# A change to a kernel

A Trainium2 kernel in raw Bass. Each change is traced through the code before it is run; then its result is given, and at the end why.

## The inputs

From the reference program:

~~~python
D_MODEL = 1024
BATCH = 1
SEQ = 256
DEPTH = 4
GRID_W = 64
CTX_LEN = 256
N_MIXERS = 3
N_A = (DEPTH + 2) // 3
N_B = (DEPTH + 1) // 3
N_C = DEPTH // 3
D_FF = 2816
FFN_CONV = 3
A_HEADS = 16
A_KV_HEADS = 4
A_HEAD_DIM = 64
A_WINDOW = 128
A_BLOCK = 128
ROPE_BASE = 10000.0
B_HEADS = 8
B_HEAD_DIM = 128
B_CONV = 3
B_CHUNK = 64
C_HEADS = 4
C_KEY_DIM = 128
C_VAL_DIM = 256
C_GATE_RANK = 16
C_GATE_TAU = 16.0
C_CHUNK = 64
NORM_EPS = 1e-5
DN_ALPHA = (2 * DEPTH) ** 0.25
DN_BETA = (8 * DEPTH) ** -0.25
kernel_name = 'hybrid_interleaved_swa_gdn_gla_prefix_dit'
~~~

The reference program's inputs, by name, type and shape:

~~~text
x: float32 [1, 256, 1024]
c: float32 [1, 1024]
ctx: float32 [1, 256, 1024]
c_ctx: float32 [1024]
ada_w: float32 [4, 1024, 6144]
ada_b: float32 [4, 6144]
ln_g: float32 [4, 2, 1024]
ln_b: float32 [4, 2, 1024]
ffn_w_up: float32 [4, 1024, 5632]
ffn_conv_w: float32 [4, 3, 2816]
ffn_conv_b: float32 [4, 2816]
ffn_w_down: float32 [4, 2816, 1024]
attn_w_qkv: float32 [2, 1024, 1536]
attn_sink: float32 [2, 16]
attn_w_o: float32 [2, 1024, 1024]
gdn_w_in: float32 [1, 1024, 4128]
gdn_conv_w: float32 [1, 3, 3072]
gdn_a_log: float32 [1, 2, 8]
gdn_dt_bias: float32 [1, 2, 8]
gdn_norm_w: float32 [1, 128]
gdn_w_o: float32 [1, 1024, 1024]
gla_w_in: float32 [1, 1024, 3104]
gla_w_gate2: float32 [1, 2, 16, 512]
gla_gate_b: float32 [1, 2, 512]
gla_norm_w: float32 [1, 256]
gla_w_o: float32 [1, 1024, 1024]
~~~

## The kernel

This version passes the check below. Parts that the changes do not touch are left out, as marked.

~~~python
from contextlib import ExitStack, contextmanager
import numpy as np
import concourse.bass as bass
from concourse import mybir
ALU = mybir.AluOpType
ACT = mybir.ActivationFunctionType
AX = mybir.AxisListType
F32 = mybir.dt.float32
F32R = mybir.dt.float32r
U8 = mybir.dt.uint8
P = 128
D = 1024
# ... lines 13 to 103 left out
class Engine:
    def __init__(self, eng, own, gate):
        self.eng, self.own, self.gate = eng, own, gate
# ... lines 107 to 110 left out
    def next(self, sem, n=1):
        self.skip(sem, n)
        v = self.at[sem.name]
        return v if self.turn is None else v + self.turn[0] * self.turn[1][sem.name]
# ... lines 115 to 117 left out
    def count(self):
        return self.next(self.own, 0)
    def stand(self):
        if self.turn is not None:
            self.eng.sem_inc(self.gate, 1)
# ... lines 123 to 125 left out
        before = dict(self.at)
# ... lines 127 to 134 left out
def build(nc, a, out):
    with ExitStack() as ctx:
# ... lines 137 to 312 left out
        z_done = sem("block_inverses_ready")
# ... lines 314 to 378 left out
        own = {e: sem(f"{e}_step") for e in ("sp", "act", "pe", "dve", "pool")}
# ... lines 380 to 640 left out
        def _(eng):
# ... lines 642 to 654 left out
                    for s in seqs(l):
                        eng.activation(u32[:, t % 2, half(s)], x[:, t, half(s)], ACT.Identity,
                                                bias=aff[:, l_aff, 2 * w + 1, t, s:s + 1],
                                                scale=aff[:, l_aff, 2 * w, t, s:s + 1]).then_inc(act.own, act.step())
                    eng.wait_ge(act.own, act.count())
                    eng.activation(u_hi[:, t, S], u32[:, t % 2, S], ACT.Copy).then_inc(uhi_ready, 1)
                    if ada_layer is not None and t in (0, 4, 5):
                        eng.wait_ge(ada_done, act.next(ada_done))
                        load_ada(ada_layer, 1 if t == 0 else t - 4, ADA_N if t == 0 else 2 * ADA_N)
            first_u = [0]
            def upper(s, first=3):
                for q, n in ((2, first), (3, 1)):
                    eng.wait_ge(w_done, act.next(w_done, n))
                    act.stand()
                    if q == 2:
                        eng.wait_ge(w_loaded[s], act.next(w_loaded[s], 16))
                        act.stand()
                    eng.activation(w_hi[:, q, :], w_raw[:, s, q * PIECE:(q + 1) * PIECE], ACT.Copy).then_inc(w_round, 1)
            def attention(l):
                slot, T = l // 3, toks(l)
                qts = range(T.start // P, TT)
                Q = unit_of_up - 10
                if last(l):
                    for n in range(Q + 1):
                        act.skip(w_loaded[n % 2], 16)
                for n in range(5):
                    if last(l) and n < 3:
                        upper((Q + n + 1) % 2)
                    else:
                        eng.wait_ge(w_done, act.next(w_done, 4))
                    for m in range(2):
                        b = bank[(n % 2) * 2 + m]
                        dst, S = (aq[:, 2 * n + m, T], T) if n < 4 else (ak[:, m, :], slice(0, TOK))
                        eng.activation(dst, b[:, S], ACT.Copy).then_inc(q_copied, 1)
                act.skip(w_done, 4)
                eng.wait_ge(rope_done, act.next(rope_done, 10))
                for gi in range(A_KV):
                    for r in (0, 64):
                        ins = eng.activation(akd[r:r + 64, gi, :], ak[64 * (gi % 2):64 * (gi % 2) + 64, gi // 2, :], ACT.Copy)
                        if (gi, r) == (A_KV - 1, 64):
                            ins.then_inc(kd_ready, 1)
                pairs = [(t, qt) for t in range(KT) for qt in qts]
                keys = lambda qt: TT if qt >= 2 else 2
                pv0 = act.next(pv_done, 0)
                for i in range(len(pairs) + 4):
                    if 0 <= i - 2 < len(pairs):
                        j = i - 2
                        NK = keys(pairs[j][1]) * P
                        if j >= 3:
                            eng.wait_ge(pv_done, pv0 + (j - 3) // 2 + 1)
                        for m in range(2):
                            eng.wait_ge(pt_ready, act.next(pt_ready))
                            eng.activation(apt[:, j % 3, m, 0:NK], bank[4 + m][:, 0:NK], ACT.Copy).then_inc(pts_ready, 1)
                    if i < len(pairs):
                        NK = keys(pairs[i][1]) * P
                        es = ast[:, 2, i % 4, :]
                        eng.wait_ge(nm_ready, act.next(nm_ready))
                        eng.activation(es, es, ACT.Exp).then_inc(act.own, act.step())
                        for m in range(2):
                            ins = eng.activation(ap_[:, i % 3, m, 0:NK], bank[2 * (i % 2) + m][:, 0:NK], ACT.Exp, scale=A_SCALE,
                                                 bias=ast[:, 1, i % 4, m:m + 1], accum_out=ast[:, 3, i % 4, m:m + 1])
                        ins.then_inc(exp_done, 1)
                    if i >= 5 and i % 2 == 1:
                        e = (i - 5) // 2
                        t, q = pairs[2 * e]
                        eng.wait_ge(pv_done, pv0 + e + 1)
                        eng.activation(u_hi[:, t, q * P:(q + 2) * P], bank[6][:, 0:256], ACT.Copy).then_inc(oh_ready, 1)
                act.skip(pv_done, len(pairs) // 2)
            def tail_hi():
                eng.wait_ge(tail_loaded, act.next(tail_loaded, 16))
                eng.activation(tw_hi[:], tw[:], ACT.Copy).then_inc(tail_h, 1)
            def delta_net():
                tail_hi()
                for p in range(17):
                    if p < 16:
                        eng.wait_ge(w_done, act.next(w_done, 4))
                    if p < 16 and not 8 <= p < 12:
                        if p in (5, 6, 7, 12):
                            eng.wait_ge(hv_ready, act.next(hv_ready, 2))
                        for m in range(2):
                            j = 2 * PROJ[p] + m
                            eng.activation(bc[:, m, :], bank[(p % 2) * 2 + m][:], ACT.Identity,
                                           scale=vec[:, GDNCW(1) + j:GDNCW(1) + j + 1]).then_inc(conv_c, 1)
                        if p == 13:
                            eng.wait_ge(z_done, act.next(z_done))
                        for m in range(2):
                            j = 2 * PROJ[p] + m
                            eng.wait_ge(conv_done, act.next(conv_done))
                            ins = eng.activation((bq, bk, bo)[j // 8][:, j % 8, :], bc[:, m, :], ACT.Silu)
                            if j < 16:
                                ins.then_inc(act.own, act.step())
                            else:
                                ins.then_inc(hv_ready, 1)
                    if 8 <= p < 12:
                        for m in range(2):
                            eng.activation(bg[:, 2 * (p - 8) + m, :], bank[(p % 2) * 2 + m][:], ACT.Silu).then_inc(gate_done, 1)
                    if 1 <= p <= 4 or p >= 13:
                        eng.wait_ge(ss_ready, act.next(ss_ready))
                        eng.activation(srow[:], bank[4][:, 0:P], ACT.Sqrt, bias=con[:, K_COL + 1:K_COL + 2]).then_inc(rt_ready, 1)
                    if p < 4 or 12 <= p < 16:
                        eng.wait_ge(act.own, act.count())
                        for m in range(2):
                            j = 2 * PROJ[p] + m
                            eng.activation(bsq[:, m, :], (bq, bk)[j // 8][:, j % 8, :], ACT.Square).then_inc(sq_h, 1)
                    if p == 1:
                        eng.wait_ge(sm_a, act.next(sm_a))
                        eng.activation(b_e[:], b_ax[:], ACT.Exp, scale=-1.0).then_inc(act.own, act.step())
                        eng.activation(gdp[:, 0, :], gdp[:, 0, :], ACT.Exp).then_inc(act.own, act.step())
                        eng.wait_ge(act.own, act.count())
                        eng.activation(b_ln[:], b_e[:], ACT.Ln, bias=1.0).then_inc(act.own, act.step())
                        eng.activation(b_beta[:], b_beta[:], ACT.Sigmoid).then_inc(sm_b, 1)
                    if p == 4:
                        eng.wait_ge(sm_a, act.next(sm_a, 2))
                        eng.activation(b_negc[:], b_ngc[:], ACT.Exp, scale=-1.0).then_inc(act.own, act.step())
                        eng.activation(b_kd[:], b_kd[:], ACT.Exp).then_inc(act.own, act.step())
                        eng.activation(b_egl[:], bank[6][:, 64:128].rearrange("p (t h) -> p t h", t=TT), ACT.Exp).then_inc(sm_b, 1)
                    if p == 5:
                        for d in range(2):
                            eng.wait_ge(zd_ready, act.next(zd_ready))
                            eng.activation(zN[d][:, 0:1024], zN[d][:, 0:1024], ACT.Exp).then_inc(ze_ready, 1)
                    if p == 6:
                        eng.wait_ge(kk32_ready, act.next(kk32_ready))
                        for m in range(2):
                            eng.activation(kkc[:, :, 16 * m:16 * m + 16].rearrange("p c t -> p t c"),
                                           bank[4 + m][:].rearrange("p (t c) -> p t c", c=32), ACT.Copy).then_inc(kkc_ready, 1)
                eng.wait_ge(sm_a, 6)
                eng.wait_ge(st_zero, act.next(st_zero))
                for s in range(TT):
                    for hg in range(2):
                        first = (s, hg) == (0, 0)
                        for d in range(2):
                            TTm = bt[d][4]
                            th = 8 * (s if d == 0 else s ^ 1) + 4 * hg
                            if first:
                                eng.wait_ge(zt_ready, act.next(zt_ready))
                            else:
                                eng.wait_ge(ty_ready, act.next(ty_ready))
                            for g in range(4):
                                R = slice(32 * g, 32 * g + 32)
                                turn = lambda t: t[R, :, th:th + 4].rearrange("p c t -> p t c")
                                ins = eng.activation(TTm[R, :, R], turn(bTT32[d]), ACT.Copy)
                                if g // 2 == d:
                                    ins = eng.activation(bT[R, :, R], turn(bT32[d]), ACT.Copy)
                            ins.then_inc(diag_ready, 1)
                        for d in range(2):
                            Dm, E = bt[d][0:2]
                            if (s, hg) == (TT - 1, 1):
                                eng.wait_ge(od_ready, 14)
                            elif not first:
                                eng.wait_ge(s_done, act.next(s_done))
                            eng.wait_ge(dm_ready, act.next(dm_ready))
                            eng.activation(Dm[:], Dm[:], ACT.Exp).then_inc(dt_ready, 1)
                            eng.activation(E[:].rearrange("p a b -> p (a b)"), bank[3 * d][:], ACT.Exp).then_inc(e_ready, 1)
                        for d in range(2):
                            Am = bt[d][5]
                            eng.wait_ge(a_ready, act.next(a_ready))
                            for q in range(2):
                                S, T = slice(64 * q + 32 * d, 64 * q + 32 * d + 32), slice(64 * q + 32 - 32 * d, 64 * q + 64 - 32 * d)
                                ins = eng.activation(Am[T, :, S], quad(bank[3 * d][T, :])[:, :, S], ACT.Copy)
                            ins.then_inc(am_ready, 1)
                        for d in range(2):
                            Am = bt[d][5]
                            S, T = slice(64 * d, 64 * d + 64), slice(64 - 64 * d, 128 - 64 * d)
                            eng.wait_ge(a_ready, act.next(a_ready))
                            eng.activation(Am[T, :, S], quad(bank[3 * d][T, :])[:, :, S], ACT.Copy).then_inc(am_ready, 1)
                eng.wait_ge(ty_ready, act.next(ty_ready, 2))
                eng.wait_ge(bo_ready, 16)
# ... lines 822 to 1030 left out
        def _(eng):
# ... lines 1032 to 1051 left out
            def tile_unit(hi, lo, banks, T, between, shared):
                for m in range(2):
# ... lines 1054 to 1063 left out
                    if m == 1:
                        eng.wait_ge(tile_done, pe.next(tile_done, 2))
                        eng.sem_inc(w_done, 4)
# ... lines 1067 to 1152 left out
            def head_finish(heads):
# ... lines 1154 to 1160 left out
                eng.sem_inc(ss_ready, 1)
# ... lines 1162 to 1524 left out
            for l in range(LAYERS):
# ... lines 1526 to 1656 left out
                eng.sem_inc(w_done, 4)
# ... lines 1658 to 1668 left out
        def _(eng):
# ... lines 1670 to 1673 left out
            def modulation(l, parts=range(6), add=True, by_block=False):
# ... lines 1675 to 1703 left out
                eng.sem_inc(mod_ready, 1)
            def modulation_first(h):
# ... lines 1706 to 1712 left out
                eng.sem_inc(mod_ready if h else mod_first, 1)
# ... lines 1714 to 1847 left out
            def z_level(d, stage):
                N, U = (t[d][:, 0:1024].rearrange("p (i j) -> p i j", j=32) for t in (zN, zT))
                a, b = (slice(0, 16), slice(16, 32)) if d == 0 else (slice(16, 32), slice(0, 16))
                if stage == 0:
                    eng.wait_ge(dve.own, dve.count())
                    eng.tensor_copy(N[:, b, b], U[:, b, b].rearrange("p j i -> p i j")).then_inc(dve.own, dve.step())
                for i in range(0, 16, 4):
                    if stage == 0:
                        z_product(N[:, a, b], N[:, b, a], U[:, a, a], i)
                    else:
                        z_product(U[:, a, b], N[:, b, b], N[:, a, b], i)
# ... lines 1859 to 1892 left out
                    for d in range(2):
                        z_row(d, i if d == 0 else 15 - i)
                    for d in range(2):
                        z_sum(d, i if d == 0 else 15 - i)
            def small_columns(part):
                raw = bank[6][:, 0:128].rearrange("p (t n) -> p t n", t=TT)
                v4 = lambda t: t.rearrange("p (t h) -> p t h", t=TT)
                if part == 0:
                    eng.wait_ge(tail_done, dve.next(tail_done))
                    eng.tensor_copy(btz[:], bank[7][0:B_TAIL, :]).then_inc(tz_ready, 1)
                if part == 1:
                    eng.wait_ge(raw_ready, dve.next(raw_ready))
                    dt = gdp[:, 1, :].unsqueeze(1).to_broadcast([P, TT, H2])
                    eng.tensor_tensor(b_x[:], raw[:, :, H2:], dt, ALU.add).then_inc(dve.own, dve.step())
                    eng.tensor_copy(b_beta[:], raw[:, :, 0:H2]).then_inc(dve.own, dve.step())
                    eng.wait_ge(dve.own, dve.count())
                    eng.scalar_tensor_tensor(b_ax[:], b_x[:], -1.0, b_x[:], ALU.mult, ALU.max).then_inc(sm_a, 1)
                if part == 2:
                    eng.wait_ge(sm_b, dve.next(sm_b))
                    eng.scalar_tensor_tensor(b_g[:], b_x[:], 0.0, b_ln[:], ALU.max, ALU.add).then_inc(dve.own, dve.step())
                    eng.wait_ge(dve.own, dve.count())
                    ea = gdp[:, 0, :].unsqueeze(1).to_broadcast([P, TT, H2])
                    eng.tensor_tensor(b_g[:], b_g[:], ea, ALU.mult).then_inc(dve.own, dve.step())
                    eng.wait_ge(dve.own, dve.count())
                    eng.tensor_scalar(b_g[:], b_g[:], -1.0, None, ALU.mult).then_inc(sm_a, 1)
                    eng.tensor_scalar(b_nbeta[:], b_beta[:], -1.0, None, ALU.mult).then_inc(dve.own, dve.step())
                if part == 3:
                    eng.wait_ge(gc_ready, dve.next(gc_ready))
                    eng.tensor_scalar(b_ngc[:], v4(bank[6][:, 0:64]), -1.0, None, ALU.mult).then_inc(dve.own, dve.step())
                    eng.wait_ge(dve.own, dve.count())
                    eng.tensor_tensor(b_kd[:], v4(bank[6][:, 64:128]), b_ngc[:], ALU.add).then_inc(sm_a, 1)
                if part == 4:
                    eng.wait_ge(sm_b, dve.next(sm_b))
                    eng.tensor_scalar(b_negc[:], b_negc[:], -1.0, None, ALU.mult).then_inc(sm_a, 3)
                    dve.skip(sm_a, 6)
            def root_inverted():
                eng.wait_ge(rt_ready, dve.next(rt_ready))
                eng.reciprocal(srow[:], srow[:]).then_inc(hf_ready, 1)
            def heads_scaled(p):
                for m in range(2):
                    j = 2 * PROJ[p] + m
                    h = (bq, bk)[j // 8][:, j % 8, :]
                    eng.wait_ge(hw_ready, dve.next(hw_ready))
                    eng.scalar_tensor_tensor(h, h, B_HD ** -0.5 if j < 8 else 1.0, bank[5 + 2 * m][:], ALU.mult, ALU.mult).then_inc(hn_ready, 1)
            def values_copied(n):
                for m in range(2):
                    eng.wait_ge(tr_ready, dve.next(tr_ready))
                    eng.tensor_copy(bv[:, :, 2 * n + m, :], bank[6 + m][:].rearrange("p (t n) -> p t n", t=TT)).then_inc(tr_used, 1)
            def delta_net():
                tail_low()
                for p in range(18):
                    if p < 16 and not 8 <= p < 12:
                        for m in range(2):
                            j = 2 * PROJ[p] + m
                            eng.wait_ge(conv_c, dve.next(conv_c))
                            conv(bc[:, m, :], bank[(p % 2) * 2 + m][:], vec[:, GDNCW(0) + j:GDNCW(0) + j + 1],
                                 vec[:, GDNCW(2) + j:GDNCW(2) + j + 1], (0, 1))
                    if 1 <= p <= 4 or 13 <= p <= 16:
                        root_inverted()
                    if 2 <= p <= 5 or p >= 14:
                        heads_scaled(p - 2)
                    if p <= 2:
                        small_columns(p)
                    if p in (4, 5):
                        small_columns(p - 1)
                    if p == 5:
                        z_decays()
                    if p == 6:
                        z_weights()
                        values_copied(0)
                        z_factors()
                        z_rows(1, 8)
                    if p == 7:
                        values_copied(1)
                        z_rows(8, 12)
                    if p == 8:
                        z_rows(12, 16)
                    if p == 9:
                        values_copied(2)
                        z_level(0, 0)
# ... lines 1973 to 1980 stand in the diff
                        eng.wait_ge(dve.own, dve.count())
                        eng.transpose(flat(bT32[0]), zT[0][:, 0:1024]).then_inc(z_done, 1)
                    if p == 15:
                        eng.transpose(bTT32[0][:], turned(0)).then_inc(dve.own, dve.step())
                        eng.wait_ge(dve.own, dve.count())
                        eng.wait_ge(z_done, dve.next(z_done))
                        eng.transpose(flat(bT32[1]), zT[1][:, 0:1024]).then_inc(zt_ready, 1)
                        eng.transpose(bTT32[1][:], turned(1)).then_inc(zt_ready, 1)
                eng.memset(bS[:], 0.0).then_inc(st_upd, 1)
                dve.skip(w_done, 64)
                for s in range(TT):
                    for hg in range(2):
                        hs = slice(hg * 4, hg * 4 + 4)
                        tls = (s, s ^ 1)
                        C = lambda b: slice(b * P, (b + 1) * P)
                        col = lambda d, b: d * B_HEADS + hg * 4 + b
                        four = lambda t, d: t[:, tls[d], col(d, 0):col(d, 0) + 4].unsqueeze(2).to_broadcast([P, 4, P])
                        for d in range(2):
                            Dm = bt[d][0]
                            eng.wait_ge(gb_ready, dve.next(gb_ready))
                            for b in range(4):
                                c = col(d, b)
                                ins = eng.tensor_scalar(Dm[:, b, :], bank[3 * d][:, C(b)], b_ngc[:, tls[d], c:c + 1], 0.0, ALU.add, ALU.min)
                            ins.then_inc(dm_ready, 1)
                        for d in range(2):
                            Dm, NLm = bt[d][0], bt[d][3]
                            eng.wait_ge(dt_ready, dve.next(dt_ready))
                            eng.wait_ge(kk_ready, dve.next(kk_ready))
                            for b in range(4):
                                c = col(d, b)
                                ins = eng.scalar_tensor_tensor(NLm[:, b, :], Dm[:, b, :], b_nbeta[:, tls[d], c:c + 1],
                                                               bank[3 * d + 1][:, C(b)], ALU.mult, ALU.mult)
                            ins.then_inc(nl_ready, 1)
                        for d in range(2):
                            AT = bt[d][2]
                            eng.wait_ge(pat_ready, dve.next(pat_ready))
                            eng.wait_ge(kq_ready, dve.next(kq_ready))
                            eng.tensor_tensor(AT[:], AT[:], quad(bank[3 * d + 2][:]), ALU.mult).then_inc(at_ready, 1)
                        for d in range(2):
                            TTm = bt[d][4]
                            eng.wait_ge(b_ready, dve.next(b_ready))
                            i, o = slice(96 * d, 96 * d + 32), slice(32 + 32 * d, 64 + 32 * d)
                            eng.tensor_copy(bT[o, :, i], quad(bank[3 * d + 1][o, :])[:, :, i])
                            for q in range(2):
                                i, o = slice(64 * q + 32 * d, 64 * q + 32 * d + 32), slice(64 * q + 32 - 32 * d, 64 * q + 64 - 32 * d)
                                ins = eng.tensor_copy(TTm[i, :, o], quad(bank[3 * d + 2][i, :])[:, :, o])
                            ins.then_inc(t_ready, 1)
                        for d in range(2):
                            Dm = bt[d][0]
                            eng.wait_ge(ks_ready, dve.next(ks_ready))
                            if d == 0:
                                eng.wait_ge(nl_ready, dve.next(nl_ready, 2))
                            for b in range(4):
                                c = col(d, b)
                                ins = eng.scalar_tensor_tensor(Dm[:, b, :], bank[6 + d][:, C(b)], b_negc[:, tls[d], c:c + 1],
                                                               bv[:, tls[d], hg * 4 + b, :], ALU.mult, ALU.add)
                            ins.then_inc(y_ready, 1)
                        for d in range(2):
                            TTm = bt[d][4]
                            i, o = slice(64 * d, 64 * d + 64), slice(64 - 64 * d, 128 - 64 * d)
                            eng.wait_ge(b_ready, dve.next(b_ready))
                            eng.tensor_copy(TTm[i, :, o], quad(bank[3 * d + 2][i, :])[:, :, o]).then_inc(t_ready, 1)
                        for d in range(2 if s < TT - 1 else 0):
                            eng.wait_ge(tr_ready, dve.next(tr_ready))
                            eng.tensor_tensor(bt[d][3][:], quad(bank[3 * d + 1][:]), four(b_kd, d), ALU.mult).then_inc(kdm_ready, 1)
                        for d in range(2):
                            eng.wait_ge(ty_ready, dve.next(ty_ready))
                            eng.tensor_tensor(bt[d][5][:], quad(bank[3 * d][:]), four(b_beta, d), ALU.mult).then_inc(vn_ready, 1)
                        for d in range(2):
                            dst = bo[:, hs, tls[d] * P:(tls[d] + 1) * P]
                            eng.wait_ge(od_ready, dve.next(od_ready))
                            if s % 2 == 0:
                                eng.tensor_copy(dst, quad(bank[6 + d][:])).then_inc(bo_ready, 1)
                            else:
                                eng.tensor_tensor(dst, dst, quad(bank[6 + d][:]), ALU.add).then_inc(bo_ready, 1)
                            if s == TT - 1:
                                continue
                            eng.wait_ge(s_done, dve.next(s_done))
                            for b in range(4):
                                c = col(d, b)
                                ins = eng.scalar_tensor_tensor(bS[:, d, hg * 4 + b, :], bS[:, d, hg * 4 + b, :], b_egl[:, tls[d], c:c + 1],
                                                               bank[3 * d + 2][:, C(b)], ALU.mult, ALU.add)
                            ins.then_inc(st_upd, 1)
                        dve.skip(t_ready, 4)
                eng.wait_ge(bo_ready, dve.next(bo_ready, 16))
                dve.skip(st_upd, 13)
            def linear_attention():
                eng.memset(cw2[:], 0.0).then_inc(dve.own, dve.step())
                eng.memset(clow[32:33, :], 1.0).then_inc(w2_zero, 1)
# ... lines 2070 to 2233 left out
            eng.sem_inc(g_done, 2)
# ... lines 2235 to 2245 left out
            eng.sem_inc(xh_ready, KT)
# ... lines 2247 to 2410 left out
~~~

## The check

Each version is built for the chip and then run in the instruction-level simulator with its race detector on. The run must end, and the outputs must be finite and agree with the reference within bounds. A version can fail by a data race, a semaphore race, a deadlock, NaN or inf, wrong values, a read of memory that it has not written, or a refusal by the build. The simulator fills memory that was never written with NaN and refuses most reads of bytes that still belong to an earlier tile. The race detector takes semaphore waits and drains, with what follows from them, as order. Queue order serves between TensorE's matmuls and transposes, except in the row-tile case below; on another engine it does not order a compute instruction's write after an earlier compute instruction's read, whatever the distance. It also counts as data races, when nothing orders them, two engines on one PSUM bank and 32-partition quadrant, reads included; two matmuls from different row tiles of one tiling mode into one bank and quadrant; and two Pool instructions in which different Q7 cores both read or both write the same 16 partitions, the cores being counted from each operand's start partition. A wait on an engine's compute instruction covers its earlier compute instructions. Most reads of SBUF or PSUM bytes last written under another tensor's name are refused, padding included.

## Change 1, to the kernel above

~~~diff
--- before.py
+++ after.py
@@ -1973,8 +1973,9 @@
                         z_level(1, 0)
                     if p == 11:
                         values_copied(3)
+                    if p == 12:
                         z_level(0, 1)
-                    if p == 12:
+                    if p == 13:
                         z_level(1, 1)
                         flat = lambda t: t[:].rearrange("p a b -> p (a b)")
                         turned = lambda d: zT[d][:, 0:1024].rearrange("p (k i) -> p i k", k=32)
~~~

### Trace

1. The diff has one hunk, inside the Vector engine's `delta_net` loop `for p in range(18)`. The first added line, `if p == 12:`, moves `z_level(0, 1)` from p = 11 to p = 12, leaving `values_copied(3)` alone at 11. The second edit turns `if p == 12:` into `if p == 13:`, which moves `z_level(1, 1)`, the lambdas `flat` and `turned`, the `dve.own` wait and the transpose of `zT[0]` into `bT32[0]` with `.then_inc(z_done, 1)`. Buffers touched include zN, zT and bT32[0]; semaphores are `z_done` and `dve.own`. No shape, bank or allocation changes.

2. First moved piece, `z_level(0, 1)`. It runs `z_product(U[:, a, b], N[:, b, b], N[:, a, b], i)` for i = 0, 4, 8, 12 on zN[0] and zT[0]. The N block it reads was written in `z_level(0, 0)` at p = 9, and `z_level(1, 0)` works on the d = 1 tiles. Does anything at p = 12 on this queue now stand before it that it must not follow? At p = 12 the Vector body has `conv(...)` for two m's, no `root_inverted` (1..4 and 13..16 only) and no `heads_scaled` (2..5 and from 14). The convolution waits on `conv_c`, which ScalarE raises at p = 12 with no `z_done` wait. So this piece can be reached. The body of `z_product` is left out; the relative order of its calls stays the same.

3. Names: `flat` and `turned` are defined at p = 13 and used at p = 13 and at p = 15 (`turned(0)`, `flat(bT32[1])`). Both uses follow the definitions.

4. Second moved piece, the `z_done` increment. Who waits on it? ScalarE's `delta_net` has `if p == 13: eng.wait_ge(z_done, act.next(z_done))`, so a value of 1 is wanted. The Vector engine itself waits at p = 15. The only printed increment is the transpose now at p = 13. Formerly it was issued at p = 12, before anything of p = 13 on this queue. Can it still be reached while ScalarE stands at that wait?

5. ScalarE at p = 13, in order: wait `w_done`; two Identity activations into `bc`, each raising `conv_c`; the wait for `z_done`; then `conv_done` waits with the Silu activations; then, because `p >= 13`, a wait on `ss_ready` and the Sqrt with `.then_inc(rt_ready, 1)`. The Sqrt stands behind the `z_done` wait.

6. Vector engine at p = 13, in order: the two `conv` calls, which wait for `conv_c` and can be met, since those increments precede ScalarE's wait. Next, `13 <= p <= 16` calls `root_inverted()`, which starts with `eng.wait_ge(rt_ready, dve.next(rt_ready))`. The `if p == 13:` block comes after it in the loop body.

7. Could an earlier `rt_ready` increment satisfy that wait? ScalarE raises it at p = 1, 2, 3, 4, then 13, 14, 15, 16: eight in all. The Vector engine calls `root_inverted` at p = 1, 2, 3, 4, then 13 to 16: also eight. Each wait asks for one more than the last, so the call at p = 13 takes the fifth increment, counted from the loop's start. Four were given at p = 1 to 4, so the fifth is exactly the Sqrt of p = 13. There is no slack.

8. The cycle is closed. The Vector engine waits for the fifth `rt_ready` before it issues the transpose that raises `z_done`; ScalarE waits for `z_done` before it issues the Sqrt that raises the fifth `rt_ready`. Each engine runs its own stream and stops at its wait; the Trainium skill describes the engines as separate instruction streams that meet only through semaphores, and ScalarE and VectorE queues as strict FIFO, so neither wait can be bypassed.

9. Remaining place: at p = 15 the bT32[1] transpose and the `zt_ready` increments come later than p = 13, so they are never reached. No race on zN or zT shows in the printed lines before the stop.

10. Weighing: the blocked pair depends on no timing, because both waits are certain on every schedule. Some unprinted code could raise `z_done` elsewhere, but the printed producer and its single count speak against that. The forecast is a hang at p = 13 of the delta-net projections.

Verdict before the run: it deadlocks (chance of passing: 3 in 100).

### Result

The version deadlocked.

~~~text
DeadlockException: Deadlock detected!
simulate(): machine quiescent with 55 timeline(s) still parked — deadlock:
  core 0 I-1280: parked on SemWait { wait: SyncWait { sync_type: semaphore, id: 109, ant_name: Some("piece_multiplied"), wait_mode: sem_ge_imm, wait_value: Some(236), wait_reg: None }, receive_overhead_ns: 35 }
  core 0 I-17817: parked on SemWait { wait: SyncWait { sync_type: semaphore, id: 155, ant_name: Some("head_roots_ready"), wait_mode: sem_ge_imm, wait_value: Some(5), wait_reg: None }, receive_overhead_ns: 7 }
[cut]
~~~

## Trying a fix

Steps 5 to 8 found this fault. I-17817, parked on "head_roots_ready" for 5, fits the fifth rt_ready wait in root_inverted(). I-1280 waits on "piece_multiplied" for 236; the message is cut before any z_done wait. The z_done producer must precede that call.

~~~diff
--- before.py
+++ after.py
@@ -1948,4 +1948,10 @@
                             conv(bc[:, m, :], bank[(p % 2) * 2 + m][:], vec[:, GDNCW(0) + j:GDNCW(0) + j + 1],
                                  vec[:, GDNCW(2) + j:GDNCW(2) + j + 1], (0, 1))
+                    if p == 13:
+                        z_level(1, 1)
+                        flat = lambda t: t[:].rearrange("p a b -> p (a b)")
+                        turned = lambda d: zT[d][:, 0:1024].rearrange("p (k i) -> p i k", k=32)
+                        eng.wait_ge(dve.own, dve.count())
+                        eng.transpose(flat(bT32[0]), zT[0][:, 0:1024]).then_inc(z_done, 1)
                     if 1 <= p <= 4 or 13 <= p <= 16:
                         root_inverted()
@@ -1976,10 +1982,4 @@
                     if p == 12:
                         z_level(0, 1)
-                    if p == 13:
-                        z_level(1, 1)
-                        flat = lambda t: t[:].rearrange("p a b -> p (a b)")
-                        turned = lambda d: zT[d][:, 0:1024].rearrange("p (k i) -> p i k", k=32)
-                        eng.wait_ge(dve.own, dve.count())
-                        eng.transpose(flat(bT32[0]), zT[0][:, 0:1024]).then_inc(z_done, 1)
                     if p == 15:
                         eng.transpose(bTT32[0][:], turned(0)).then_inc(dve.own, dve.step())
~~~

At p = 13 the Vector engine now needs only conv_c, raised before ScalarE's z_done wait, and then raises z_done before asking for the fifth rt_ready. No count changes. The open risk is storage: z_level(0, 1) now follows the p = 12 convolutions, whose conv_done releases the Silu writes into bq or bk. If zN or zT shares those bytes, a race appears. The declarations are left out, so that risk weighs heavily. Chance of passing: 58 in 100.

The patched version passed the check.

The run confirms that the cycle is gone and that the storage race feared in the forecast does not show; the patched version was not run on a chip. The patch cures the fault and keeps both moves. "needs only conv_c" is false: the block also has `eng.wait_ge(dve.own, dve.count())`, met by the engine's own earlier work. `conv` and `z_product` are left out.

## Why change 1 failed

The rule is that a wait must not stand before an increment on one queue when the other engine gives the awaited count only after that same increment. It comes from the code's counts, with the Trainium skill's overview page: separate instruction streams that meet only through semaphores. Before the change the `z_done` transpose stood at p = 12, a whole pass ahead of `root_inverted()` at p = 13. A chip would hang too (not run).

The trace in hindsight. The forecast was right, and for the real cause. Step 8 decided it, resting on step 7's count, and both hold. Step 10 left open that "Some unprinted code could raise `z_done` elsewhere"; the result settles that nothing rescued the wait. Steps 2 and 9 touched left-out code, but the verdict did not rest on it; the patched version, which keeps `z_level(0, 1)` at p = 12, ran without a race. No second fault was named, and none showed.

To carry over. When a block that raises a semaphore moves to a later loop pass, list the waits that now stand before it on its own queue, and check whether any needs an increment that the other engine issues only after waiting for that same semaphore.
